# A change to a kernel

A Trainium2 kernel in Tile. Each change is traced through the code before it is run; then its result is given, and at the end why.

## The inputs

From the reference program:

~~~python
D_MODEL = 1024
BATCH = 1
SEQ = 1024
DEPTH = 1
CHUNK = 64
Q_BLOCK = 128
MLA_WIDTH = D_MODEL // 2
MLA_V_DIM = 64
MLA_HEADS = MLA_WIDTH // MLA_V_DIM
MLA_QK_NOPE = 64
MLA_QK_ROPE = 32
MLA_Q_RANK = D_MODEL // 4
MLA_KV_RANK = D_MODEL // 8
ROPE_THETA = 10000.0
GDN_WIDTH = D_MODEL // 4
GDN_HEAD_DIM = 64
GDN_HEADS = GDN_WIDTH // GDN_HEAD_DIM
GDN_CONV = 4
POOL_WIDTH = D_MODEL - MLA_WIDTH - GDN_WIDTH
POOL_WINDOWS = (2, 4, 8, 16)
POOL_GROUPS = 4
POOL_GROUP_DIM = POOL_WIDTH // POOL_GROUPS
MIX_WIDTH = MLA_WIDTH + GDN_WIDTH + POOL_WIDTH
IN_SIZES = (MLA_Q_RANK, MLA_KV_RANK, MLA_QK_ROPE, GDN_WIDTH, GDN_WIDTH, GDN_WIDTH, GDN_WIDTH, GDN_HEADS, GDN_HEADS, POOL_WIDTH)
IN_PROJ_DIM = sum(IN_SIZES)
N_GROUPS = 4
EXPERTS_PER_GROUP = 8
N_EXPERTS = N_GROUPS * EXPERTS_PER_GROUP
TOP_K = 2
EXPERT_FF = D_MODEL // 4
MOE_BLOCK = 128
DEEPNORM_ALPHA = (2 * DEPTH) ** 0.25
DEEPNORM_BETA = (8 * DEPTH) ** -0.25
LN_EPS = 1e-5
RMS_EPS = 1e-6
F32 = jnp.float32
def setup_inputs(seed=0):
    out = dict(first_inputs(seed))
    for name, value in second_inputs(seed + 1).items():
        if name != "x":
            out[name + "_2"] = value
    return out
def setup_inputs(seed=0):
    import zlib
    import numpy as np
    out = dict(_drawn_inputs(seed))
    spreads = {}
    factors = {'mla_q_norm': 8.0,
     'mla_kv_norm': 6.065,
     'gdn_out_norm': 3.46,
     'pool_scale': 3.654,
     'router_b_group': 8.0,
     'router_b_expert': 8.0,
     'ffn1_norm_2': 2.93,
     'mix_norm_2': 4.642,
     'na_rpb_2': 8.0,
     'ssm_lam_re_2': 64.0,
     'ssm_lam_im_2': 18.203,
     'ssm_log_dt_2': 18.929,
     'ssm_b_re_2': 35.968,
     'ssm_b_im_2': 37.375,
     'ssm_c_re_2': 35.597,
     'ssm_c_im_2': 35.936,
     'ssm_glu_b_2': 64.0,
     'ffn2_norm_2': 3.345,
     'ple_norm_2': 51.744}
    for name, (base, spread) in spreads.items():
        noise = np.random.default_rng([zlib.crc32(name.encode()), seed]).standard_normal(out[name].shape)
        drawn = base * np.exp(spread * noise) if base else spread * noise
        out[name] = __import__('jax').numpy.asarray(drawn.astype(out[name].dtype))
    for name, factor in factors.items():
        out[name] = (out[name] * factor).astype(out[name].dtype)
    return out
~~~

## The kernel

This version passes the check below. Parts that the changes do not touch are left out, as marked.

~~~python
import itertools
import math
from contextlib import ExitStack
import numpy as np
import concourse.bass as bass
import concourse.tile as tile
from concourse import mybir
from concourse._compat import with_exitstack
import concourse._compat as _compat
def _quiet(msg, *args, **kwargs):
    pass
_compat.warn_once_per_call_stack = _quiet
# ... lines 13 to 23 left out
T = 1024
# ... lines 25 to 31 left out
def shape_constants():
    c = {}
    p = np.arange(128)
    same = (p[:, None] // 64) == (p[None, :] // 64)
# ... lines 36 to 49 left out
    ang = (np.arange(T, dtype=f)[:, None] * inv[None, :]).astype(f)
    cos, sin = np.cos(ang).astype(f).T, np.sin(ang).astype(f).T
    rt = np.ones((128, T), f)
# ... lines 53 to 94 left out
def lay_out(x):
    f = np.float32
    o = {}
    col = lambda a: np.asarray(a, f).reshape(-1, 128).T
# ... lines 99 to 120 left out
    o["xT"] = np.asarray(x["x"])[0].T
# ... lines 122 to 177 left out
    o["na_bt"] = bt.reshape(8, 128, 1024)
# ... lines 179 to 191 left out
    o["pT"] = np.asarray(x["p_2"])[0, 0].T
# ... lines 193 to 197 left out
def kernel_body(ctx: ExitStack, tc: tile.TileContext, I, C, out, taps=None, stop=99):
    nc = tc.nc
    taps = taps or {}
    sb = ctx.enter_context(tc.tile_pool(name="sb", bufs=1))
    pp = ctx.enter_context(tc.tile_pool(name="pp", bufs=1, space=PSUM))
    dr = ctx.enter_context(tc.tile_pool(name="dr", bufs=1, space=DRAM))
# ... lines 204 to 206 left out
    def raw(name="raw", cols=1024):
        return sb.tile([128, cols], F32, name=name, tag="raw", bufs=3)
    def tmp(name="tmp"):
        return sb.tile([128, NH], F32, name=name, tag="tmp", bufs=4)
    def tmpG(name="tmpG"):
        return sb.tile([128, NH], F32, name=name, tag="tmpG", bufs=2)
    def sub(name, cols=1024):
        return sb.tile([128, cols], F32, name=name, tag="sub", bufs=2)
# ... lines 215 to 218 left out
        return sb.tile([128, cols], dt, name=name, tag=f"s_{name}", bufs=bufs)
    def const(cols, name, dt=F32):
        return sb.tile([128, cols], dt, name=name)
    def late(cols, name):
        return sb.tile([128, cols], F32, name=name, tag="late", bufs=2)
# ... lines 224 to 227 left out
    nc.sync.dma_start(vecs, I["vecs"])
    sq, sq1 = const(4 * 128, "sqc"), late(4 * 128, "sq1")
    ident, strict, lowerT, before, run64, tot0, tot1, ropesel = (s[:, i * 128:(i + 1) * 128] for s in (sq, sq1) for i in range(4))
# ... lines 231 to 247 left out
    class W2:
        def __init__(self, src, cols, alloc=None, eng=None, stage=None, pin=False, scale=None, later=False):
            r = (stage or raw)("raw")
            i = (eng or nc.sync).dma_start(r[:, :cols], src)
            if pin:
                tc.keep_in_program_order(i)
            self.parts, self.todo = [], (r, cols, alloc, scale)
            if not later:
                self.split()
        def split(self):
            r, cols, alloc, scale = self.todo
            for s in range(0, cols, NH):
                n = min(NH, cols - s)
                hi, lo = (alloc or tW)("wh", F32R), (alloc or tW)("wl", F32R)
                if scale:
                    nc.gpsimd.tensor_mul(r[:, s:s + n], r[:, s:s + n], scale[s // NH])
                hilo(hi[:, :n], lo[:, :n], r[:, s:s + n])
                self.parts.append((hi, lo))
        def __call__(self, a, n):
            hi, lo = self.parts[a // NH]
            a %= NH
            return hi[:, a:a + n], lo[:, a:a + n]
# ... lines 270 to 283 left out
    def sum_squares(srcs, bank, eng=nc.vector):
        acc = tmp("acc")
        for i, s in enumerate(srcs):
            if i == 0:
                nc.scalar.activation(acc, s, AF.Square)
            else:
                t = tmp("sqt")
# ... lines 291 to 302 left out
    def scale_shift(k):
        acc, st = tD("macc")[:, 0:256], [al("wm") for al in (tW, tW, tC, tC)]
        for i, d in enumerate(st):
            queue(d, I["w_mod1"][k, :, i * NH:(i + 1) * NH])
# ... lines 307 to 325 left out
    def load(k):
        xk, wr_ = (tB("xk"), tB("xk")), tB("wk")
        for h in range(2):
            queue(xk[h], I["xT"][k * 128:(k + 1) * 128, half(h)])
        queue(wr_[:, 0:384], I["w_in_k"][k])
        return xk, wr_
    def first_products(k, ss1, xk, wr_):
        for h in range(2):
            t_ = tmp("ht")
# ... lines 335 to 360 left out
    def w_in_tile(j):
        return W2(I["w_in_fm"][j].rearrange("p k f -> p (k f)"), 1024)
# ... lines 363 to 365 left out
    def mod_rows(i, h):
        acc, acc2 = tD("macc"), None
        for k in (0, 4, 1, 5, 2, 6, 3, 7):
            r = tC("wm")
            nc.sync.dma_start(r, I["w_mod"][k * 128:(k + 1) * 128, i * 1024 + h * NH:i * 1024 + (h + 1) * NH])
# ... lines 371 to 382 left out
        nc.sync.dma_start(bm[0:1, :], I["rows"][i:i + 1, half(h)])
# ... lines 384 to 399 left out
    for j in range(6):
        w, w_next = w_next, None
        xin = sub("xin", 3 + T)
# ... lines 403 to 421 left out
    wz = [W2(I["w_in_z"][:, 4 * i:4 * i + 4, :].rearrange("p k f -> p (k f)"), 1024) for i in range(2)]
# ... lines 423 to 432 left out
    nc.scalar.dma_start(gs, I["gdn_s"][0:1, :].to_broadcast([128, 72]))
# ... lines 434 to 558 left out
    yT = dr.tile([D, T], F32, name="yT")
    def store_yT(row, h, ps, scale=None, alloc=tmp):
# ... lines 561 to 565 left out
        nc.sync.dma_start(yT[row * 128:(row + 1) * 128, half(h)], y)
        tap("yT", lambda a: a[row * 128:(row + 1) * 128, half(h)], y)
# ... lines 568 to 570 left out
    for j in range(2):
# ... lines 572 to 578 left out
        pw = tmp("pw")[:, 0:128]
        nc.gpsimd.memset(pw, 0.0)
        for q in range(2):
            nc.scalar.dma_start(pw[q * 64:(q + 1) * 64, q * 64:(q + 1) * 64], I["pool_w"][2 * j + q])
        src = dl
        for n in range(1, 3 if j == 0 else 5):
# ... lines 585 to 587 left out
            nc.vector.tensor_add(d[:, s:T], src[:, s:T], src[:, 0:T - s])
            src = d
            for q in range(2):
# ... lines 591 to 596 left out
                nc.vector.scalar_tensor_tensor(dl[r, 16:T], d[r, 16:T], rc[r, j * 17 + 16:j * 17 + 17], dl[r, 16:T],
# ... lines 598 to 625 left out
    for j in range(3):
        w = w_in_tile(j)
        for h in range(2):
# ... lines 629 to 632 left out
            s_ = tmp("sq")
# ... lines 634 to 657 left out
    for h in range(2):
        rb = bkA("rb")
        bcast_rows(lrs[:, 4 * h:4 * h + 4], rb)
        for j in range(2):
            t_ = tmp("cn")
# ... lines 663 to 667 left out
        t_ = tmp("cn")
# ... lines 669 to 676 left out
    wv = W2(I["w_v"], 512)
# ... lines 678 to 798 left out
    def brow(src, i, alloc):
        a = [alloc("row") for _ in range(2)]
# ... lines 801 to 803 left out
    xr1 = [dr.tile([T, NH], F32, name=f"xr1{n}") for n in range(2)]
    gt1, w_half = [], {}
    def wo_load(n):
        if n == 0:
            gt1.extend(brow(modrows, 0, tA))
            for k in (6, 7):
                for h in range(2):
                    yt[k, h] = W2(yT[k * 128:(k + 1) * 128, half(h)], NH, tA, stage=sub)
        w_half[n] = [W2(I["w_out"][k * 128:(k + 1) * 128, half(n)], NH, tB, stage=sub, scale=gt1[n:]) for k in range(4, 8)]
    def wo_first(n, t):
        x_ = tmpG("x_")
        nc.sync.dma_start(x_, I["x"][t * 128:(t + 1) * 128, half(n)])
# ... lines 816 to 821 left out
    mrow32 = tmp("mrow32")
# ... lines 823 to 827 left out
    def head_in(hd):
        w = W2(I["w_qk"][hd], 320)
        qT, kT = {}, {}
        for h in range(2):
# ... lines 832 to 834 left out
            t_ = tmp("q")
# ... lines 836 to 878 left out
    def turn(hd, qb):
        o = []
        for i, (p_, n) in enumerate(P_.pop((hd, qb))):
# ... lines 882 to 884 left out
            pt = tmp("PT")
# ... lines 886 to 919 left out
    for i in range(len(order) + LEAD):
# ... lines 921 to 938 left out
        if i == 58:
            for h in range(2):
                for k in range(2):
                    yt[k, h] = W2(yT[k * 128:(k + 1) * 128, half(h)], NH, tA)
    if stop <= 2:
        return
    wo = [W2(I["w_out"][k * 128:(k + 1) * 128, :], 1024, (tW, tW, tW, tC)[k], scale=gt1) for k in range(4)]
    for i in range(10, 16):
        wo_first(*firsts[i])
    lg, lb, sc2, sh2 = brow(I["rows"], 4, tE), brow(I["rows"], 5, tE), brow(modrows, 2, tE), brow(modrows, 1, tE)
    for n in range(2):
        u = tmp("u")
# ... lines 951 to 956 left out
    nc.scalar.dma_start(wr, I["w_router"].rearrange("p k c -> p (k c)"))
    br = const(36, "br")
    nc.scalar.dma_start(br, I["b_router"][0:1, :].to_broadcast([128, 36]))
# ... lines 960 to 962 left out
    h2d = [dr.tile([T, NH], F32, name=f"h2d{n}") for n in range(2)]
    r1d = [dr.tile([T, NH], F32, name=f"r1d{n}") for n in range(2)]
# ... lines 965 to 991 left out
    def router(t, h2):
        for h in range(2):
# ... lines 994 to 996 left out
            hT_ = tmp("h2T")
# ... lines 998 to 1002 left out
    def load_weights(e, part, down=None):
        ws = []
        for name in part:
            src = I["moe_w_" + name][bass.ds(e * 128, 128), :]
# ... lines 1007 to 1054 left out
    V = nc.vector
# ... lines 1056 to 1060 left out
        V.tensor_reduce(m, z, axis=AX.X, op=ALU.max)
        V.tensor_sub(v3(d, n), z, m[:, :, None].to_broadcast([128, 8, n]))
        V.tensor_scalar(o, d, 0.0, None, op0=ALU.is_equal)
        V.tensor_mul(v3(o, n), v3(o, n), desc8[:, None, 8 - n:8].to_broadcast([128, 8, n]))
        V.tensor_reduce(q, v3(o, n), axis=AX.X, op=ALU.max)
# ... lines 1066 to 1068 left out
    gp = ctile("gp", 8)
    nc.scalar.activation(gd, gd, AF.Exp)
    V.tensor_reduce(gp, v3(gd, 4), axis=AX.X, op=ALU.add)
    V.reciprocal(gp, gp)
# ... lines 1073 to 1077 left out
    V.scalar_tensor_tensor(sel, o1, NEG, sel, op0=ALU.mult, op1=ALU.add)
# ... lines 1079 to 1085 left out
    V.tensor_mul(w1, gp, dn)
# ... lines 1087 to 1115 left out
    for t in range(8):
        for a in range(2):
            R, W = tmp("R")[:, 0:CAP], Rw[a][:, t * 64:(t + 1) * 64]
# ... lines 1119 to 1124 left out
        V.tensor_scalar(f[r], ps, 0.5, beyond[r], op0=ALU.is_lt, op1=ALU.mult)
# ... lines 1126 to 1130 left out
    with tc.issue_after(tabled):
        xb, xend, zero = ctile("xb", 32), ctile("xend", 32), ctile("zero", 32)
        V.memset(zero, 1.0)
        V.tensor_scalar(xb, cnt, float(CAP), None, op0=ALU.is_gt)
        for j in range(2, -(-T // CAP)):
            V.scalar_tensor_tensor(xb, cnt, float(CAP * j), xb, op0=ALU.is_gt, op1=ALU.add)
        V.tensor_tensor_scan(xend, zero, xb, 0.0, op0=ALU.mult, op1=ALU.add)
# ... lines 1138 to 1154 left out
    XMAX = (2 * T - 2) // CAP
# ... lines 1156 to 1162 left out
    def expert_up(xg, ws):
# ... lines 1164 to 1176 left out
        a_ = tmp("a")[0:CAP]
# ... lines 1178 to 1180 left out
    def expert_down(a_, wd, dst, ws):
# ... lines 1182 to 1186 left out
        for n in range(2):
# ... lines 1188 to 1193 left out
            nc.gpsimd.indirect_dma_start(out=r1d[n], out_offset=bass.IndirectOffsetOnAxis(ap=dst[0:CAP, :], axis=0), in_=y,
                                         in_offset=None, bounds_check=T - 1, oob_is_err=False, compute_op=ALU.add)
# ... lines 1196 to 1213 left out
    def ffn_weights(i, f, alloc=None):
        return [W2(I[f"ffn{i}{c}"][f].rearrange("p k f -> p (k f)"), 1024, al) for c, al in (("_g", None), ("_u", alloc))]
    ws0 = ffn_weights(1, 0)
    ple_d = dr.tile([D, T], F32, name="ple_d")
    pr_ = {}
    for k in range(2):
        for h in range(2):
            pr_[k, h] = tW("pT")
            nc.sync.dma_start(pr_[k, h], I["pT"][k * 128:(k + 1) * 128, half(h)])
    for q in range(4):
        pr_[q] = tC("pw")
        nc.sync.dma_start(pr_[q].rearrange("p (d c) -> p d c", d=2), I["ple_w_proj"][2 * q:2 * q + 2].rearrange("d p k f -> p d (k f)"))
# ... lines 1226 to 1247 left out
    with tc.For_i(0, nc.values_load(nextra[0:1, 0:1], min_val=0, max_val=XMAX)) as ik:
# ... lines 1249 to 1254 left out
        for t in range(8):
            for a in range(2):
                R = tmp("R")
# ... lines 1258 to 1284 left out
    x_d = dr.tile([D, T], F32, name="x_d")
# ... lines 1286 to 1333 left out
    def second_norm(h, X):
# ... lines 1335 to 1349 left out
        acc = sq_sum[h] = tmp("acc")
        for i, k in enumerate(G_ORDER):
# ... lines 1352 to 1356 left out
            t_ = t2[k, h] = (tmp if h else tC)("hn")
# ... lines 1358 to 1387 left out
    def norm_seven(r, g, h, X):
        for k in G_ORDER:
# ... lines 1390 to 1393 left out
            elif k >= 4:
                def val(j, l):
                    t_ = tmp("hn")
# ... lines 1397 to 1401 left out
    def feed_forward(i, X, entry, after, ws0=None):
        name = f"ffn{i}"
        act_d = dr.tile([22, 2, 128, NH], F32, name=name + "_act")
        src = lambda f, c: I[name + "_" + c][f].rearrange("p k f -> p (k f)")
# ... lines 1406 to 1429 left out
        def second_half():
# ... lines 1431 to 1438 left out
            for f in range(2):
                gu = tmp("sg"), tmp("su")
# ... lines 1441 to 1474 left out
        def product(n):
# ... lines 1476 to 1484 left out
            elif q == 1:
                u2[m] = tmp("u2")
                V.tensor_add(u2[m], s_[m], b)
            elif q == 3:
                u3[m] = tmp("u3")
# ... lines 1490 to 1499 left out
        def w2(f, c, al):
            return W2(src(f, c), 1024, al)
        ws = [ws0 or [w2(0, c, tW) for c in "gu"]]
        def start_pair():
            ws.append([W2(src(1, c), 1024, al, later=True) for c, al in (("g", tW), ("u", tE))])
# ... lines 1505 to 1523 left out
        def down_loads(p):
            o = blocks[p] = {}
            al = iter({0: "rr", 1: "re", 2: "ss", 3: "ee", 4: "rr", 5: "re", 6: "ss", 7: "ee", 8: "rr", 9: "re"}[p])
            for j in range(2):
                s, a = I[name + "_d"][(2 * p + j) * 128:(2 * p + j + 1) * 128, :], next(al)
# ... lines 1529 to 1541 left out
        spare = itertools.cycle((tmp, tmp, tmp, tmp, tmpG, tmpG))
# ... lines 1543 to 1616 left out
        for f in (20, 21):
            s = raw("wd")
            nc.sync.dma_start(s, I[name + "_d"][f * 128:(f + 1) * 128, :])
# ... lines 1620 to 1665 left out
    un = []
    X1 = Seven()
    rT = feed_forward(1, X1, first_entry, lambda h, r: un.append(norm_split(r, "mix", h)), ws0)
# ... lines 1669 to 1687 left out
        V.tensor_scalar(n, n, MAGIC, None, op0=ALU.add)
        V.tensor_scalar(n, n, MAGIC, None, op0=ALU.subtract)
# ... lines 1690 to 1694 left out
        V.tensor_scalar(q, q, 1.0, None, op0=ALU.add)
        V.tensor_scalar(n, n, 127.0, None, op0=ALU.add)
        V.tensor_copy(ni.bitcast(I32), n)
        V.tensor_scalar(ni.bitcast(I32), ni.bitcast(I32), 23, None, op0=ALU.logical_shift_left)
# ... lines 1699 to 1703 left out
        V.tensor_scalar(n, n, MAGIC, None, op0=ALU.add)
        V.tensor_scalar(n, n, MAGIC, None, op0=ALU.subtract)
# ... lines 1706 to 1727 left out
    def ssm_prepare():
# ... lines 1729 to 1764 left out
        V.tensor_scalar(u, a_, 8.0, None, op0=ALU.mult)
        V.tensor_copy(r8s, dexp(pg, u))
        V.tensor_scalar(u, ang, 8.0, None, op0=ALU.mult)
# ... lines 1768 to 1770 left out
        for i in range(2):
            b, c = tD("ssmb"), tD("ssmc")
            nc.sync.dma_start(b, I["ssm_b"][i])
            nc.sync.dma_start(c, I["ssm_c"][i])
# ... lines 1775 to 1850 left out
        V.tensor_scalar(pn, ph, MAGIC, None, op0=ALU.add)
        V.tensor_scalar(pn, pn, MAGIC, None, op0=ALU.subtract)
# ... lines 1853 to 1858 left out
    def ssm_taps(kt):
# ... lines 1860 to 1864 left out
        nc.sync.dma_start(dd[96:128, :], I["ssm_d"][0:1, :].to_broadcast([32, NH]))
# ... lines 1866 to 1868 left out
        V.tensor_add(kt[0][96:128, :], kt[0][96:128, :], dd[96:128, :])
        kd = d_kd.rearrange("g i l o -> l i g o")
        for s_ in range(8):
            src = kt[0][s_ * 16:(s_ + 1) * 16, :].rearrange("p (g o) -> p g o", o=16)
            nc.sync.dma_start(kd[s_], src)
            if s_:
                src = kt[1][s_ * 16:(s_ + 1) * 16, :].rearrange("p (g o) -> p g o", o=16)
                nc.sync.dma_start(kd[7 + s_], src)
    r_d = dr.tile([D, T], F32, name="r_d")
    for (k, h), r in rT.items():
        nc.sync.dma_start(r_d[k * 128:(k + 1) * 128, half(h)], r)
        tap("h3T", lambda a: a[k * 128:(k + 1) * 128, half(h)], r)
    qk_d = dr.tile([1024, T], F32, name="qk_d")
    s_d = dr.tile([NH, 8, 128], F32, name="s_d")
    g_d = dr.tile([2048, T], F32, name="g_d")
    def proj2(src, j, h, w):
        b = bkA()
        for k in range(8):
            mm3(b, *w(k * 128, 128), *un[h][0][k], k == 0, k == 7)
        return b
    wv2 = [W2(I["w2_v"][k * 128:(k + 1) * 128, :], NH, tB) for k in range(8)]
    v2 = {}
    for t in range(8):
        b = bkA()
        c = slice((t % 4) * 128, (t % 4 + 1) * 128)
        for k in range(8):
            hi, lo = un[t // 4][0][k]
            mm3(b, hi[:, c], lo[:, c], *wv2[k](0, NH), k == 0, k == 7)
        v2[t] = tC("v2")
        nc.scalar.mul(v2[t], b, un[t // 4][2][:, t % 4:t % 4 + 1])
    st = ssm_prepare()
    kt = [tD("taps") for _ in range(2)]
    blocks = [(dirn, blk) for dirn in range(2) for blk in range(4)]
    for j in range(4):
        for n in (2 * j, 2 * j + 1):
            ssm_block(st, *blocks[n], kt[blocks[n][0]])
        w = W2(I["w2_s"][j].rearrange("p k f -> p (k f)"), 1024)
        for h in range(2):
            b = proj2("s", j, h, w)
            y = tmp("sp")
            V.tensor_mul(y.rearrange("p (s c) -> p s c", s=8), *(a.rearrange("p (c s) -> p s c", s=8) for a in (b, un[h][1])))
            nc.sync.dma_start(s_d[j * 128:(j + 1) * 128, :, h * 64:(h + 1) * 64], y.rearrange("p (s c) -> p s c", s=8))
    gate_src = lambda j: I["w2_gate"][j].rearrange("p k f -> p (k f)")
    X7 = {(n_, g): un[l][0][g + 4 * j] for n_, j, l in (("B11", 0, 0), ("B21", 1, 0), ("B22", 1, 1)) for g in range(4)}
    def gate_out(j, h, y):
        nc.scalar.activation(y, y, AF.Sigmoid)
        nc.sync.dma_start(g_d[j * 128:(j + 1) * 128, half(h)], y)
    def block_sums(g, late):
        x = {}
        for j in range(1 if late else 2):
            r = (sub if j else raw)("rg")
            nc.sync.dma_start(r[:, 0:T], r_d[(g + 4 * j) * 128:(g + 4 * j + 1) * 128, :])
            for l in range(2):
                x[j, l] = r[:, half(l)]
        def times(j, l):
            o = tE("hn")
            nc.scalar.mul(o, x[j, l], vec("mix", g + 4 * j))
            return o
        def less(j, l, a, n_=None):
            o = tmpG("T")
            V.scalar_tensor_tensor(o, x[j, l], vec("mix", g + 4 * j), a, op0=ALU.mult, op1=ALU.subtract)
            if n_:
                X7[n_, g] = al = [{"T1": tA, "T4": tD}.get(n_, tB)("x7", F32R) for _ in range(2)]
                hilo(*al, o)
            return o
        if late:
            less(0, 1, times(0, 0), "T1")
        else:
            less(1, 0, less(1, 1, less(0, 1, times(0, 0)), "T2"), "T4")
            less(1, 1, times(0, 1), "T3")
    for j in range(8):
        if j < 4:
            ssm_angles(st[4], *blocks[2 * j])
            ssm_angles(st[4], *blocks[2 * j + 1])
        w = W2(I["w2_qk"][j].rearrange("p k f -> p (k f)"), 1024)
        if j > 3:
            block_sums(j - 4, False)
        for h in ((0, 1) if j < 7 else (1, 0)):
            b = proj2("qk", j, h, w)
            y = tmp("qp")
            V.tensor_mul(y, b, un[h][1])
            nc.scalar.dma_start(qk_d[j * 128:(j + 1) * 128, half(h)], y)
    ssm_taps(kt)
    for g in range(4):
        block_sums(g, True)
    A7, ops7, u7 = {}, {}, {}
    def gate_operand(p, q):
        if q == 0:
            o = A7[p] = {}
            for i_ in range(2):
                r = raw("wg")
                nc.sync.dma_start(r, gate_src(2 * p + i_))
                for j in range(2):
                    o[f"A{i_ + 1}{j + 1}"] = r[:, half(j)]
            s_ = sub("S")
            o["S3"], o["S1"], o["S2"] = s_[:, half(0)], o["A21"], s_[:, half(1)]
            nc.gpsimd.tensor_sub(o["S3"], o["A11"], o["A21"])
            nc.gpsimd.tensor_add(o["S1"], o["A21"], o["A22"])
            nc.gpsimd.tensor_sub(o["S2"], o["S1"], o["A11"])
        hi, lo = ops7[p, q] = tW("wh", F32R), tW("wl", F32R)
        hilo(hi, lo, A7[p][("A11", "S2", "A12", "S3", "S1", "A22", "S4")[q]])
        if q == 2:
            o = A7[p]
            o["S4"] = o["A12"]
            nc.gpsimd.tensor_sub(o["S4"], o["A12"], o["S2"])
    def gate_product(p, q):
        b = (bkA, bkP)[q % 2]()
        hi, lo = ops7.pop((p, q))
        for k in range(4):
            c = slice(k * 128, (k + 1) * 128)
            mm3(b, hi[:, c], lo[:, c], *X7[("B11", "T2", "B21", "T3", "T1", "T4", "B22")[q], k], k == 0, k == 3)
        if q == 0:
            u7[1] = tmpG("s1")
            nc.scalar.copy(u7[1], b)
        elif q in (1, 3):
            u7[q // 2 + 2] = tmp("u")
            V.tensor_add(u7[q // 2 + 2], u7[q // 2 + 1], b)
        else:
            f, h, a = {2: (0, 0, 1), 4: (1, 1, 3), 5: (1, 0, 3), 6: (0, 1, 2)}[q]
            y = tmp("gp")
            V.tensor_add(y, u7[a], b)
            if q == 4:
# ... lines 1991 to 1997 stand in the diff
        if n >= 5:
            gate_product(*steps7[n - 5])
    g4 = lambda a: a.rearrange("p (n c) -> p n c", n=4)
    yq = {}
    for q in range(4):
        U, Tq = [], []
        for i in range(2):
            u_ = tA("U")
            src = s_d[(q * 8 + i * 4) * 16:(q * 8 + i * 4 + 4) * 16].rearrange("(g i) s c -> s i g c", i=16)
            for s_ in range(8):
                nc.sync.dma_start(g4(u_)[s_ * 16:(s_ + 1) * 16], src[s_])
            U.append(u_)
            t_ = tA("Tq")
            kd = d_kd[q * 8 + i * 4:q * 8 + i * 4 + 4].rearrange("g i l o -> i g (l o)")
            for s_ in range(8):
                nc.sync.dma_start(g4(t_)[s_ * 16:(s_ + 1) * 16], kd[:, :, s_ * 16:s_ * 16 + 128])
            Tq.append(t_)
        X = {}
        for dirn in range(2):
            n = dirn * 4 + q
            mi = [tA("mi") for _ in range(2)]
            cs = [tA("cs") for _ in range(2)]
            for i in range(2):
                nc.sync.dma_start(mi[i], d_mi[n, i])
                nc.sync.dma_start(cs[i], d_ph[n, i])
            bi = (bkB("ire"), bkB("iim"))
            for i in range(2):
                for j in range(4):
                    for g in range(2):
                        gg_ = 2 * j + g
                        nc.tensor.matmul(bi[i][g * 64:(g + 1) * 64, j * 128:(j + 1) * 128],
                                         mi[i][:, j * 128 + g * 64:j * 128 + (g + 1) * 64],
                                         U[gg_ // 4][:, (gg_ % 4) * 128:(gg_ % 4 + 1) * 128], start=True, stop=True)
            rev = (lambda a: g4(a)) if dirn == 0 else (lambda a: g4(a)[:, :, ::-1])
            d0 = tA("d0")
            nc.gpsimd.tensor_copy(g4(d0), r8s[:, dirn * 16 + q * 4:dirn * 16 + q * 4 + 4, None].to_broadcast([128, 4, 128]))
            nc.gpsimd.memset(g4(d0)[:, :, 0:1], 0.0)
            z = [tA("zre"), tA("zim")]
            x_ = tmpG("x_")
            V.tensor_mul(g4(z[0]), rev(bi[0]), g4(cs[0]))
            V.tensor_mul(g4(x_), rev(bi[1]), g4(cs[1]))
            V.tensor_add(z[0], z[0], x_)
            x_ = tmpG("x_")
            V.tensor_mul(g4(z[1]), rev(bi[1]), g4(cs[0]))
            V.tensor_mul(g4(x_), rev(bi[0]), g4(cs[1]))
            V.tensor_sub(z[1], z[1], x_)
            for i in range(2):
                V.tensor_tensor_scan(z[i], d0, z[i], 0.0, op0=ALU.mult, op1=ALU.add)
            xr_, xi_ = tA("xre"), tA("xim")
            to = (lambda a: g4(a)[:, :, 1:128]) if dirn == 0 else (lambda a: g4(a)[:, :, 0:127][:, :, ::-1])
            fr = lambda a: g4(a)[:, :, 0:127]
            edge = slice(0, 1) if dirn == 0 else slice(127, 128)
            for o_, p_, m_, op in ((xr_, 0, 1, ALU.subtract), (xi_, 1, 0, ALU.add)):
                x_, y_ = tmpG("x_"), tA("y_")
                nc.gpsimd.tensor_mul(x_, z[p_], cs[0])
                V.tensor_mul(y_, z[m_], cs[1])
                nc.gpsimd.memset(g4(o_)[:, :, edge], 0.0)
                V.tensor_tensor(to(o_), fr(x_), fr(y_), op=op)
            cr = [tA("cr") for _ in range(2)]
            for i in range(2):
                nc.sync.dma_start(cr[i], d_cr[n, i])
            X[dirn] = (xr_, xi_, cr)
        by = (bkB("ye"), bkB("yo"))
        for j in range(4):
            for g in range(2):
                gg_ = 2 * j + g
                r = slice(g * 64, g * 64 + 64)
                c = slice(j * 128, (j + 1) * 128)
                o_ = by[g][:, c]
                nc.tensor.matmul(o_, U[gg_ // 4][:, (gg_ % 4) * 128:(gg_ % 4 + 1) * 128],
                                 Tq[gg_ // 4][:, (gg_ % 4) * 128:(gg_ % 4 + 1) * 128], start=True, stop=False)
                for dirn in range(2):
                    xr_, xi_, cr = X[dirn]
                    nc.tensor.matmul(o_, xr_[r, c], cr[0][r, c], start=False, stop=False)
                    nc.tensor.matmul(o_, xi_[r, c], cr[1][r, c], start=False, stop=dirn == 1)
        for th in range(2):
            yq[q, th] = tW("yq")
            for g in range(2):
                src = by[g].rearrange("p (n t o) -> p t n o", n=4, t=8)[:, th * 4:th * 4 + 4]
                dst = yq[q, th].rearrange("p (t g n o) -> p t g n o", t=4, g=2, n=4)[:, :, g]
                nc.scalar.activation(dst, src, AF.Gelu_apprx_tanh)
    nas = {}
    cm = const(64, "cm")
    nc.scalar.dma_start(cm, C["colmask"])
    nm32, nm = tmp("nm32"), const(320, "nm", BF16)
    nc.scalar.dma_start(nm32[0:2, 0:320], C["namask"])
    V.tensor_copy(nm[0:2, :], nm32[0:2, 0:320])
    hq2, P2, cur2 = {}, {}, {}
    def na_head_in(hd):
        q_, kh_, kl_ = {}, {}, {}
        for nm_, row in (("q", hd * 64), ("k", 512 + hd * 64)):
            r = raw("na")
            for i in range(2):
                nc.sync.dma_start(r[i * 64:(i + 1) * 64, 0:T], qk_d[row:row + 64, :])
            for h in range(2):
                if nm_ == "q":
                    q_[h] = tB("qs", F32R)
                    nc.scalar.mul(q_[h], r[:, half(h)], 0.125)
                    V.scalar_tensor_tensor(q_[h][64:128, :], r[64:128, half(h)], 0.125, q_[h][64:128, :].bitcast(F32),
                                           op0=ALU.mult, op1=ALU.subtract)
                else:
                    kh_[h], kl_[h] = tB("kh", F32R), tB("kl", F32R)
                    hilo(kh_[h], kl_[h], r[:, half(h)])
        bt_ = sub("bt")
        nc.sync.dma_start(bt_, I["na_bt"][hd])
        b3 = bt_.rearrange("p (d c) -> p d c", d=16)
        nc.gpsimd.tensor_add(b3, b3, cm[:, None, :].to_broadcast([128, 16, 64]))
        hq2[hd] = q_, kh_, kl_, bt_, small(8, "rsum2")
    NA_K0 = (0, 0, 0, 1, 2, 3, 4, 4)
    NA_D0 = (7, 5, 3, 3, 3, 3, 3, 1)
    def na_scores(hd, i):
        q_, kh_, kl_, bt_, rsum = hq2[hd]
        qs = q_[i // 4][:, (i % 4) * 128:(i % 4 + 1) * 128]
        mid = 2 <= i <= 5
        banks, k0 = [], NA_K0[i]
        for n in ((3, 2) if mid else (4,)):
            b = bkA("sc")
            c = 0
            while c < n:
                kk = k0 + c
                m = min(n - c, 4 - kk % 4)
                s_ = slice((kk % 4) * 128, (kk % 4 + m) * 128)
                o_ = b[:, c * 128:(c + m) * 128]
                nc.tensor.matmul(o_, qs, kh_[kk // 4][:, s_], start=True, stop=False)
                first, last = mid and not banks and c == 0, mid and bool(banks) and c + m == n
                nc.tensor.matmul(o_, qs, kl_[kk // 4][:, s_], start=False, stop=not (first or last))
                if first:
                    nc.tensor.matmul(b[:, 0:64], nm[0:2, 0:128], nm[0:2, 128:192], start=False, stop=True)
                if last:
                    nc.tensor.matmul(b[:, 128:256], nm[0:2, 0:128], nm[0:2, 192:320], start=False, stop=True)
                c += m
            k0 += n
            banks.append((b, n))
        mx, nb, sm = small(2, "mx", bufs=4), small(1, "nb", bufs=4), small(2, "sm", bufs=4)
        P, off = [], NA_D0[i] * 64
        for j, (b, n) in enumerate(banks):
            p_ = tD("P2")
            V.tensor_tensor_reduce(p_[:, 0:n * 128], b[:, 0:n * 128], bt_[:, off:off + n * 128], 1.0, -3.0e38,
                                   op0=ALU.add, op1=ALU.max, accum_out=mx[:, j:j + 1])
            off += n * 128
            P.append((p_, n))
        if mid:
            V.tensor_max(mx[:, 0:1], mx[:, 0:1], mx[:, 1:2])
        V.tensor_scalar_mul(nb, mx[:, 0:1], -1.0)
        for j, (p_, n) in enumerate(P):
            nc.scalar.activation(p_[:, 0:n * 128], p_[:, 0:n * 128], AF.Exp, bias=nb, accum_out=sm[:, j:j + 1])
        if mid:
            V.tensor_add(sm[:, 0:1], sm[:, 0:1], sm[:, 1:2])
        V.reciprocal(rsum[:, i:i + 1], sm[:, 0:1])
        P2[hd, i] = P
    def na_weigh(hd, i):
        bo, kk = cur2["bo"], NA_K0[i]
        total, done = sum(n for _, n in P2[hd, i]), 0
        for j, (p_, n) in enumerate(P2.pop((hd, i))):
            b = bkP("pt")
            for c in range(n):
                nc.tensor.transpose(b[:, c * 128:(c + 1) * 128], p_[:, c * 128:(c + 1) * 128], ident)
            pt = tmp("PT2")
            nc.scalar.copy(pt[:, 0:n * 128], b[:, 0:n * 128])
            for c in range(n):
                nc.tensor.matmul(bo[:, i * 64:(i + 1) * 64], pt[:, c * 128:(c + 1) * 128],
                                 v2[kk + done][:, hd * 64:(hd + 1) * 64], start=done == 0, stop=done == total - 1)
                done += 1
    def na_head_out(hd):
        bo, rsum = cur2["bo"], hq2.pop(hd)[4]
        if hd % 2 == 0:
            cur2["ym"] = [tD("ym2") for h in range(2)]
        ym = cur2["ym"]
        for h in range(2):
            y3 = ym[h].rearrange("p (q c) -> p q c", q=4)[:, :, (hd % 2) * 64:(hd % 2) * 64 + 64]
            V.tensor_mul(y3, bo[:, h * 256:(h + 1) * 256].rearrange("p (q c) -> p q c", q=4),
                         rsum[:, h * 4:(h + 1) * 4, None].to_broadcast([128, 4, 64]))
        if hd % 2 == 1:
            for h in range(2):
                b = bkP()
                for q in range(4):
                    nc.tensor.transpose(b[:, q * 128:(q + 1) * 128], ym[h][:, q * 128:(q + 1) * 128], ident)
                al = tE if hd < 4 else tB
                nas["a", hd // 2, h] = (al("nah", F32R), al("nal", F32R))
                hilo(*nas["a", hd // 2, h], b)
                if "naT" in taps:
                    y = tmp("yo2")
                    nc.scalar.copy(y, b)
                    tap("naT", lambda a: a[(hd // 2) * 128:(hd // 2 + 1) * 128, half(h)], y)
    NA_LEAD = 3
    order = [(hd, i) for hd in range(8) for i in (2, 0, 3, 1, 4, 6, 5, 7)]
    for n in range(len(order) + NA_LEAD):
        if n < len(order):
# ... lines 2186 to 2206 left out
    for j in range(4):
        w = W2(I["glu_w"][j].rearrange("p k f -> p (k f)"), NH)
        yn = raw("yn")
        for th in range(2):
# ... lines 2211 to 2215 left out
            dst = yn[:, 0:T].rearrange("p (c s) -> p s c", s=8)[:, (4 if th == 0 else 0):(8 if th == 0 else 4)][:, ::-1]
# ... lines 2217 to 2221 left out
        tap("s5T", lambda a: a[j * 128:(j + 1) * 128, :], yn[:, 0:T])
    ms = {}
    for d in range(8):
        wa = W2(I["w_attn_out"][d].rearrange("p k f -> p (k f)"), NH)
        ws = W2(I["w_ssm_out"][d].rearrange("p k f -> p (k f)"), NH)
        gr = {}
        for i, br_ in enumerate("as"):
            gr[br_] = raw("gr")
            nc.scalar.dma_start(gr[br_][:, 0:T], g_d[i * 1024 + d * 128:i * 1024 + (d + 1) * 128, :])
        for h in range(2):
            m_, x_ = tmp("m"), tmp("m2")
# ... lines 2233 to 2251 left out
    for h in range(2):
        for d in G_ORDER:
            w = W2(I["w2_out"][d].rearrange("p k f -> p (k f)"), 1024)
# ... lines 2255 to 2271 left out
    def ple_gate(d, h, c, n):
        if (d, h) not in pw:
            pw[d, h] = W2(I["ple_w_gate"][d].rearrange("p k f -> p (k f)"), 1024, tW if h == 0 or d < 3 else tA if d < 7 else tB)
# ... lines 2275 to 2280 left out
        g_, r = tmp("pg")[:, c_], r2[d, h][:, c]
# ... lines 2282 to 2322 left out
def kernel(**inputs):
# ... lines 2324 to 2330 left out
    out = nc.dram_tensor("out_0_dram", (1, T, D), F32, kind="ExternalOutput").ap()
# ... lines 2332 to 2336 left out
~~~

## The check

Each version is built for the chip and then run in the instruction-level simulator with its race detector on. The run must end, and the outputs must be finite and agree with the reference within bounds. A version can fail by a data race, a semaphore race, a deadlock, NaN or inf, wrong values, a read of memory that it has not written, or a refusal by the build. The simulator fills memory that was never written with NaN and refuses most reads of bytes that still belong to an earlier tile. Tile gives a tile its slot at its first write; tiles of one tag take their slots in the order in which the code first writes them, while other ready work may be reordered; a deadlock over slots is found when the kernel is built. The race detector takes semaphore waits and drains, with what follows from them, as order. Queue order serves between TensorE's matmuls and transposes, except in the row-tile case below; on another engine it does not order a compute instruction's write after an earlier compute instruction's read, whatever the distance. It also counts as data races, when nothing orders them, two engines on one PSUM bank and 32-partition quadrant, reads included; two matmuls from different row tiles of one tiling mode into one bank and quadrant; and two Pool instructions in which different Q7 cores both read or both write the same 16 partitions, the cores being counted from each operand's start partition. A wait on an engine's compute instruction covers its earlier compute instructions. Most reads of SBUF or PSUM bytes last written under another tensor's name are refused, padding included.

## Change 1, to the kernel above

~~~diff
--- before.py
+++ after.py
@@ -1991,12 +1991,19 @@
                 V.tensor_add(u7[2], u7[2], b)
             nc.gpsimd.tensor_mul(y, y, un[h][1])
             gate_out(2 * p + f, h, y)
-    steps7 = [(p, q) for p in range(8) for q in range(7)]
+    steps7 = [(p, q) for p in range(7) for q in range(7)]
     for n in range(len(steps7) + 5):
         if n < len(steps7):
             gate_operand(*steps7[n])
         if n >= 5:
             gate_product(*steps7[n - 5])
+    for j in (14, 15):
+        w = W2(gate_src(j), 1024)
+        for h in range(2):
+            b = proj2("g", j, h, w)
+            y = tmp("gp")
+            V.tensor_mul(y, b, un[h][1])
+            gate_out(j, h, y)
     g4 = lambda a: a.rearrange("p (n c) -> p n c", n=4)
     yq = {}
     for q in range(4):
~~~

### Trace

1. The one hunk, in order.
 - `range(8)` becomes `range(7)` in `steps7`: 49 steps instead of 56, covering gate tiles 0 to 13.
 - The added loop runs for j = 14, 15. Each trip makes a `W2` of `gate_src(j)` (one tag `raw` tile, four tW tiles), two `proj2` calls (a `bkA` bank each, reads of `un[h][0][0..7]`), a `tmp("gp")`, a multiply by `un[h][1]`, and `gate_out` into `g_d`.

2. Do indices still cover `g_d`? Pairs p = 0..6 call `gate_out(2 * p + f, h, y)` for j = 0..13, and the new loop adds 14 and 15. With h = 0, 1 that is 16 x 2 writes into 2048 = 16 x 128 rows. At the last step n = 53, `gate_product(*steps7[48])` is (6, 6), so the pipeline drains fully. Nothing is missed or doubled.

3. Is the arithmetic the same? `gate_operand` takes A11 and A12 as the two halves of gate row 2p, that is k 0..3 and k 4..7. `w(k * 128, 128)` picks the same columns: k = 0..3 from part 0, k = 4..7 from part 1. The operand `un[h][0][k]` holds what X7 calls B11, B21 and B22, and the scale `un[h][1]` comes afterwards in both forms. Values agree as long as the `un` tiles still exist.

4. Are the new operands legal? `V.tensor_mul(y, b, un[h][1])` has one PSUM input on VectorE; the Trainium skill (PSUM page) permits one. `proj2` is already called with 1024-column weights for `w2_qk`. The bank comes from `bkA` and Tile adds the waits. This closes.

5. Which `un` tiles did the old gate path read? X7 lists `("B11", 0, 0), ("B21", 1, 0), ("B22", 1, 1)`: `un[0][0][0..3]`, `un[0][0][4..7]`, `un[1][0][4..7]`. B12, that is `un[1][0][0..3]`, is absent: four hi/lo pairs, 8 tiles. Their last readers before the change are the `proj2("qk", 7, 1, w)` matmuls; the `h` order `(0, 1) if j < 7 else (1, 0)` puts h = 1 first there. The new `proj2("g", 14, 1, w)` and `proj2("g", 15, 1, w)` move that last read to after 49 gate steps.

6. Who needs those 8 slots in between? `block_sums(g, True)` for g = 0..3 calls `less(0, 1, times(0, 0), "T1")`, allocating two `tA("x7", F32R)` tiles each: exactly 8 tA tiles. The other sums are made earlier: T2 and T3 take 16 tB tiles, the count `wv2` used in tB (8 x hi/lo), and T4 takes 8 tD tiles. Only T1 is delayed until after the last qk product, and it takes exactly as many tiles as B12 gives up. The lines with `norm_split` and the bufs of tA are left out, so the tag of `un[1][0][0..3]` is not printed; the split `late` and reversed order at j = 7 point to it.

7. If T1 takes B12's slots, what follows? A T1 first write waits for release of `un[1][0][k]`, which now depends on the matmuls of j = 15, h = 1. Can those run before T1? Their weights are tW tiles written after the 98 tW tiles of 49 steps. `gate_operand` runs 5 steps ahead, so old tW tiles come free only as `gate_product` consumes them. Step (0, 4) selects "T1". With six operand pairs the visible lead, the tW tiles of j = 14 cannot be reached unless (0, 4) has run, short of a pool of about a hundred tiles. The tag's first writes keep code order, so reordering does not help.

8. The loop closes: T1 write waits for B12's release, release waits for the `proj2("g", ...)` matmuls, they wait for tW slots, tW slots wait for product (0, 4), and that waits for T1. This is not a stale read, since Tile holds the slot until the last accessor.

9. Remaining places: `raw` tiles of j = 14 follow those of pair 6 in order; `tmp("gp")` is consumed by the `g_d` store; `un[h][1]` was already read until the end of the old loop. These close.

10. Forecast: no arithmetic or operand fault appears. The extended life of `un[1][0][0..3]` is the fault expected first, as a slot deadlock at build; the remaining doubt is the unseen tag and size of tA, since spare slots for the 8 T1 tiles would let it pass.

Verdict before the run: it deadlocks (chance of passing: 14 in 100).

### Result

The version deadlocked.

~~~text
DeadlockException: Deadlock detected!
Tile x7_21679 (needed by I-21681, InstTensorCopy from kernel.py::238) is waiting for a slot of tag 'A' of pool 'sb' (bufs=26); all of that tag's slots are held by hnh_19588, hnh_19592, hnh_19596, hnh_19600, hnh_19604, hnh_19608, hnh_19612, hnh_19616, hnh_19737, hnh_19741, hnh_19745, hnh_19749, hnh_19753, hnl_19589, hnl_19593, hnl_19597, hnl_19601, hnl_19605, hnl_19609, hnl_19613, hnl_19617, hnl_19738, hnl_19742, hnl_19746, hnl_19750, hnl_19754.
Tile T_21697 (needed by I-21698, InstTensorScalarPtr from kernel.py::1929) is waiting for a slot of tag 'tmpG' of pool 'sb' (bufs=2); all of that tag's slots are held by T_21677, T_21687.
Tile wg_21715 (needed by I-21716, InstDMACopy from kernel.py::1960) is waiting for a slot of tag 'raw' of pool 'sb' (bufs=3); all of that tag's slots are held by rg_21693, rg_21703, wg_21713.
If the tiles on a line above must be live at the same time, raise bufs= for their tag or give some of them another tag.
  line 2339, in kernel: with tile.TileContext(nc, schedule_with_timeline_sim=True) as tc:
~~~

## Trying a fix

Steps 6 to 8 found it: `x7_21679` is the first T1 tile, and tag 'A' (bufs=26) is full with 13 `hnh` and 13 `hnl` tiles. The tmpG and raw lines are the backlog behind it. The repair puts B12's last reads before the late `block_sums`.

~~~diff
--- before.py
+++ after.py
@@ -1949,4 +1949,11 @@
             V.tensor_mul(y, b, un[h][1])
             nc.scalar.dma_start(qk_d[j * 128:(j + 1) * 128, half(h)], y)
+    for j in (14, 15):
+        w = W2(gate_src(j), 1024)
+        for h in ((0, 1) if j < 15 else (1, 0)):
+            b = proj2("g", j, h, w)
+            y = tmp("gp")
+            V.tensor_mul(y, b, un[h][1])
+            gate_out(j, h, y)
     ssm_taps(kt)
     for g in range(4):
@@ -1998,11 +2005,4 @@
         if n >= 5:
             gate_product(*steps7[n - 5])
-    for j in (14, 15):
-        w = W2(gate_src(j), 1024)
-        for h in range(2):
-            b = proj2("g", j, h, w)
-            y = tmp("gp")
-            V.tensor_mul(y, b, un[h][1])
-            gate_out(j, h, y)
     g4 = lambda a: a.rearrange("p (n c) -> p n c", n=4)
     yq = {}
~~~

The two direct gate rows now precede every T1 tile, so B12's release depends only on raw, tW, tmp and bank slots that the preceding `w2_qk` products already recycle. All 32 writes of `g_d` remain, and `un[h][1]` is still live. The remaining risk is a tile written inside the partly printed `ssm_taps`, whose turn now follows these products, or a later fault that the deadlock hid. Neither is indicated by the printed code. Chance of passing: 89 in 100.

The patched version passed the check.

The pass confirms that with `proj2("g", ...)` for j = 14, 15 ahead of `block_sums(g, True)`, the build finds a slot for the T1 tiles and the values agree; the patched version was not run on a chip. The patch cures the fault and keeps the seven-pair `steps7` and both direct rows. It gives up only their place after the gate loop. Neither hunk was tested alone.

## Why change 1 failed

The rule, from the check and from how Tile releases a tile: a slot is freed only after its tile's last accessor, and tiles of one tag are first written in code order. Before the change, `proj2("qk", 7, 1, w)`, written ahead of every T1 tile, held the last reads of `un[1][0][0..3]`, so that release waited for nothing written later.

On a chip. The build stops while the instructions are being ordered, so no program exists and nothing reaches a chip.

The trace in hindsight. The forecast was right, and steps 5 to 7 decided it. The tag of `un[1]` was on left-out lines, as step 6 said; the message shows 'A' full with 13 `hnh` and `hnl` pairs. The lines that allocate them are left out; taken as 13 of the 16 pairs of `un`, they must include the four pairs of B12, since the kernel above passes.

Step 8 closes the loop with "they wait for tW slots"; the message names no tW tag. The stall comes earlier, on tmpG and raw, at the second `wg` load of pair 0. The tmpG and raw lines are thus not only a backlog, as the try called them, but links of the cycle. `T_21677` and `T_21687` stay held until they are split into T1 tiles, so `T_21697` cannot be written and `rg_21693` and `rg_21703` are not released. With `wg_21713` they fill raw, and behind `wg_21715` waits the raw tile of j = 14, which feeds one of the new reads of B12. Step 9 is false in "These close" for raw: the tiles of j = 14 do follow pair 6, but that order on a full raw tag is what blocks them. The other counts hold: 49 steps, 98 tW tiles, 16 tB, 8 tD.

To carry over. When a change adds a read of an old tile after later code, check which tiles written in between take that tile's slots, and whether the new reader's own tiles queue, on any tag, behind tiles whose release needs them.
